# Hand-over from the attention input projections to attention: pacing of the background modulation GEMV, staging of the gate output, and staging of the first V load

A Trainium2 kernel in Tile, reviewed for correctness before it was run.

## The reference

~~~python
import jax, jax.numpy as jnp
from jax import lax
import numpy as np
D_MODEL = 2048
BATCH = 1
SEQ = 128
DEPTH = 2
DEC_BATCH = 1
DEC_SEQ = 512
PAST_LEN = 256
GRID_W = 64
N_MIXERS = 2
N_ATTN_LAYERS = (DEPTH + 1) // 2
N_LRU_LAYERS = DEPTH // 2
HEAD_DIM = 128
N_HEADS = D_MODEL // HEAD_DIM
N_KV_HEADS = N_HEADS // 4
Q_PER_KV = N_HEADS // N_KV_HEADS
ATTN_WIDTH = N_HEADS * HEAD_DIM
KV_WIDTH = N_KV_HEADS * HEAD_DIM
AXIS_DIM = HEAD_DIM // 2
ROPE_THETA = 10000.0
Q_BLOCK = 128
LRU_WIDTH = D_MODEL
LRU_BLOCKS = 8
LRU_BLOCK_DIM = LRU_WIDTH // LRU_BLOCKS
CONV_WIDTH = 4
CONV_LEFT = (CONV_WIDTH - 1) // 2
CONV_RIGHT = CONV_WIDTH - 1 - CONV_LEFT
RG_C = 8.0
EPS = 1e-6
kernel_name = 'hybrid_dit_gqa_rglru_step'
F32 = jnp.float32
def rms_norm(x, g):
    xf = x.astype(F32)
    y = xf * lax.rsqrt(jnp.mean(xf * xf, axis=-1, keepdims=True) + EPS)
    return (y * g.astype(F32)).astype(x.dtype)
def adaln(cond, w_mod, b_mod):
    m = jax.nn.silu(cond) @ w_mod + b_mod
    shift, scale, gate = jnp.split(m[:, None, :], 3, axis=-1)
    return shift, scale, gate
def axial_rope_tables(n):
    rows = n // GRID_W
    row = jnp.repeat(jnp.arange(rows, dtype=F32), GRID_W)
    col = jnp.tile(jnp.arange(GRID_W, dtype=F32), rows)
    inv = ROPE_THETA ** (-jnp.arange(0, AXIS_DIM, 2, dtype=F32) / AXIS_DIM)
    ar = row[:, None] * inv
    ac = col[:, None] * inv
    ang = jnp.concatenate([ar, ar, ac, ac], axis=-1)
    return jnp.cos(ang), jnp.sin(ang)
def rotate_half(u):
    h = u.shape[-1] // 2
    return jnp.concatenate([-u[..., h:], u[..., :h]], axis=-1)
def apply_axial_rope(x, cos, sin):
    rot = jnp.concatenate([rotate_half(x[..., :AXIS_DIM]), rotate_half(x[..., AXIS_DIM:])], axis=-1)
    out = x.astype(F32) * cos[None, :, None, :] + rot.astype(F32) * sin[None, :, None, :]
    return out.astype(x.dtype)
def blocked_attention(q, k, v):
    b, nq = q.shape[0], q.shape[1]
    nb = nq // Q_BLOCK
    qb = q.reshape(b, nb, Q_BLOCK, N_KV_HEADS, Q_PER_KV, HEAD_DIM).swapaxes(0, 1)
    scale = HEAD_DIM ** -0.5
    def one_block(qblk):
        s = jnp.einsum('bqkgd,bskd->bkgqs', qblk, k, preferred_element_type=F32) * scale
        p = jax.nn.softmax(s, axis=-1).astype(v.dtype)
        return jnp.einsum('bkgqs,bskd->bqkgd', p, v)
    o = lax.map(one_block, qb)
    return o.swapaxes(0, 1).reshape(b, nq, ATTN_WIDTH)
def attn_in(h, w_in, q_norm, k_norm):
    b, n, _ = h.shape
    p = h @ w_in
    q, k, v, g = jnp.split(p, [ATTN_WIDTH, ATTN_WIDTH + KV_WIDTH, ATTN_WIDTH + 2 * KV_WIDTH], axis=-1)
    q = rms_norm(q.reshape(b, n, N_HEADS, HEAD_DIM), q_norm)
    k = rms_norm(k.reshape(b, n, N_KV_HEADS, HEAD_DIM), k_norm)
    v = v.reshape(b, n, N_KV_HEADS, HEAD_DIM)
    return q, k, v, g
def attn_context(h, w_in, q_norm, k_norm, w_out):
    q, k, v, g = attn_in(h, w_in, q_norm, k_norm)
    o = blocked_attention(q, k, v)
    return (o * jax.nn.silu(g)) @ w_out, k, v
def attn_latent(h, ck, cv, w_in, q_norm, k_norm, w_out):
    q, k, v, g = attn_in(h, w_in, q_norm, k_norm)
    cos, sin = axial_rope_tables(h.shape[1])
    q = apply_axial_rope(q, cos, sin)
    k = apply_axial_rope(k, cos, sin)
    keys = jnp.concatenate([ck.astype(k.dtype), k], axis=1)
    vals = jnp.concatenate([cv.astype(v.dtype), v], axis=1)
    o = blocked_attention(q, keys, vals)
    return (o * jax.nn.silu(g)) @ w_out
def centred_depthwise_conv(x, w, b):
    n = x.shape[1]
    xp = jnp.pad(x, ((0, 0), (CONV_LEFT, CONV_RIGHT), (0, 0)))
    return sum((xp[:, j:j + n] * w[j] for j in range(CONV_WIDTH)), b)
def block_diag_linear(x, w, b):
    bsz, n, _ = x.shape
    y = jnp.einsum('bnhi,hij->bnhj', x.reshape(bsz, n, LRU_BLOCKS, LRU_BLOCK_DIM), w)
    return y.reshape(bsz, n, LRU_WIDTH) + b
def rglru_coeffs(x, w_a, b_a, w_x, b_x, lam):
    r = jax.nn.sigmoid(block_diag_linear(x, w_a, b_a).astype(F32))
    i = jax.nn.sigmoid(block_diag_linear(x, w_x, b_x).astype(F32))
    log_a = RG_C * r * jax.nn.log_sigmoid(lam.astype(F32))
    a = jnp.exp(log_a)
    mult = jnp.sqrt(-jnp.expm1(2.0 * log_a))
    return a, mult * i * x.astype(F32)
def _combine(e1, e2):
    a1, b1 = e1
    a2, b2 = e2
    return a1 * a2, a2 * b1 + b2
def linear_scan(a, b, h0, reverse):
    idx = -1 if reverse else 0
    b = b.at[:, idx].add(a[:, idx] * h0)
    _, h = lax.associative_scan(_combine, (a, b), axis=1, reverse=reverse)
    return h
def lru_mixer(h, h0_fwd, h0_bwd, w_in, conv_w, conv_b, w_a, b_a, w_x, b_x, lam, w_out):
    xb, gb = jnp.split(h @ w_in, 2, axis=-1)
    xb = centred_depthwise_conv(xb, conv_w, conv_b)
    hs = []
    finals = []
    for d, (h0, rev) in enumerate(((h0_fwd, False), (h0_bwd, True))):
        a, b = rglru_coeffs(xb, w_a[d], b_a[d], w_x[d], b_x[d], lam[d])
        hd = linear_scan(a, b, h0.astype(F32), rev)
        hs.append(hd)
        finals.append(hd[:, 0] if rev else hd[:, -1])
    y = (hs[0] + hs[1]).astype(h.dtype)
    out = (y * jax.nn.silu(gb)) @ w_out
    return out, jnp.stack(finals, axis=1).astype(h.dtype)
def setup_inputs(seed: int = 0) -> dict:
    key = jax.random.key(seed)
    ks = jax.random.split(key, 24)
    def nrm(k, shape, std):
        return std * jax.random.normal(k, shape, F32)
    a0 = jax.random.uniform(ks[22], (N_LRU_LAYERS, 2, LRU_WIDTH), F32, minval=0.9, maxval=0.999)
    s = a0 ** (1.0 / RG_C)
    lru_lambda = jnp.log(s) - jnp.log1p(-s)
    in_w = ATTN_WIDTH + 2 * KV_WIDTH + ATTN_WIDTH
    return {
        'x_prompt': nrm(ks[0], (BATCH, SEQ, D_MODEL), 1.0),
        'x_sample': nrm(ks[1], (DEC_BATCH, DEC_SEQ, D_MODEL), 1.0),
        'c': nrm(ks[2], (DEC_BATCH, D_MODEL), 1.0),
        'cache_k': nrm(ks[3], (DEC_BATCH, N_ATTN_LAYERS, PAST_LEN, N_KV_HEADS, HEAD_DIM), 1.0),
        'cache_v': nrm(ks[4], (DEC_BATCH, N_ATTN_LAYERS, PAST_LEN, N_KV_HEADS, HEAD_DIM), 1.0),
        'state_lru': nrm(ks[5], (DEC_BATCH, N_LRU_LAYERS, 2, LRU_WIDTH), 0.5),
        'c_ctx': nrm(ks[6], (D_MODEL,), 1.0),
        'w_mod': nrm(ks[7], (DEPTH, D_MODEL, 3 * D_MODEL), 0.5 * D_MODEL ** -0.5),
        'b_mod': nrm(ks[8], (DEPTH, 3 * D_MODEL), 0.01),
        'g_pre': 1.0 + nrm(ks[9], (DEPTH, D_MODEL), 0.05),
        'g_post': 1.0 + nrm(ks[10], (DEPTH, D_MODEL), 0.05),
        'w_in_attn': nrm(ks[11], (N_ATTN_LAYERS, D_MODEL, in_w), D_MODEL ** -0.5),
        'q_norm': 1.0 + nrm(ks[12], (N_ATTN_LAYERS, HEAD_DIM), 0.05),
        'k_norm': 1.0 + nrm(ks[13], (N_ATTN_LAYERS, HEAD_DIM), 0.05),
        'w_out_attn': nrm(ks[14], (N_ATTN_LAYERS, ATTN_WIDTH, D_MODEL), ATTN_WIDTH ** -0.5),
        'w_in_lru': nrm(ks[15], (N_LRU_LAYERS, D_MODEL, 2 * LRU_WIDTH), D_MODEL ** -0.5),
        'conv_w': nrm(ks[16], (N_LRU_LAYERS, CONV_WIDTH, LRU_WIDTH), CONV_WIDTH ** -0.5),
        'conv_b': nrm(ks[17], (N_LRU_LAYERS, LRU_WIDTH), 0.01),
        'w_rg_a': nrm(ks[18], (N_LRU_LAYERS, 2, LRU_BLOCKS, LRU_BLOCK_DIM, LRU_BLOCK_DIM), LRU_BLOCK_DIM ** -0.5),
        'b_rg_a': nrm(ks[19], (N_LRU_LAYERS, 2, LRU_WIDTH), 0.01),
        'w_rg_x': nrm(ks[20], (N_LRU_LAYERS, 2, LRU_BLOCKS, LRU_BLOCK_DIM, LRU_BLOCK_DIM), LRU_BLOCK_DIM ** -0.5),
        'b_rg_x': nrm(ks[21], (N_LRU_LAYERS, 2, LRU_WIDTH), 0.01),
        'lru_lambda': lru_lambda,
        'w_out_lru': nrm(ks[23], (N_LRU_LAYERS, LRU_WIDTH, D_MODEL), LRU_WIDTH ** -0.5),
    }
def reference(x_prompt, x_sample, c, cache_k, cache_v, state_lru, c_ctx, w_mod, b_mod, g_pre, g_post,
              w_in_attn, q_norm, k_norm, w_out_attn, w_in_lru, conv_w, conv_b,
              w_rg_a, b_rg_a, w_rg_x, b_rg_x, lru_lambda, w_out_lru):
    y_p = x_prompt
    y_s = x_sample
    new_k, new_v, new_h = [], [], []
    for l in range(DEPTH):
        j = l // N_MIXERS
        sh_c, sc_c, ga_c = adaln(c_ctx[None, :], w_mod[l], b_mod[l])
        sh_s, sc_s, ga_s = adaln(c, w_mod[l], b_mod[l])
        hp = rms_norm(y_p, g_pre[l]) * (1.0 + sc_c) + sh_c
        hs = rms_norm(y_s, g_pre[l]) * (1.0 + sc_s) + sh_s
        if l % N_MIXERS == 0:
            mp, kc, vc = attn_context(hp, w_in_attn[j], q_norm[j], k_norm[j], w_out_attn[j])
            ms = attn_latent(hs, cache_k[:, j], cache_v[:, j], w_in_attn[j], q_norm[j], k_norm[j], w_out_attn[j])
            new_k.append(kc)
            new_v.append(vc)
        else:
            zeros = jnp.zeros((hp.shape[0], LRU_WIDTH), F32)
            mp, fin = lru_mixer(hp, zeros, zeros, w_in_lru[j], conv_w[j], conv_b[j],
                                w_rg_a[j], b_rg_a[j], w_rg_x[j], b_rg_x[j], lru_lambda[j], w_out_lru[j])
            ms, _ = lru_mixer(hs, state_lru[:, j, 0], state_lru[:, j, 1], w_in_lru[j], conv_w[j], conv_b[j],
                              w_rg_a[j], b_rg_a[j], w_rg_x[j], b_rg_x[j], lru_lambda[j], w_out_lru[j])
            new_h.append(fin)
        y_p = y_p + ga_c * rms_norm(mp, g_post[l])
        y_s = y_s + ga_s * rms_norm(ms, g_post[l])
    new_cache_k = jnp.stack(new_k, axis=1)
    new_cache_v = jnp.stack(new_v, axis=1)
    new_state_lru = jnp.stack(new_h, axis=1)
    return (y_p, y_s, new_cache_k, new_cache_v, new_state_lru)
_drawn_inputs = setup_inputs
def setup_inputs(seed=0):
    import zlib
    import numpy as np
    out = dict(_drawn_inputs(seed))
    spreads = {}
    factors = {'g_post': 2.7, 'q_norm': 8.0, 'b_rg_a': 38.689, 'b_rg_x': 8.0}
    for name, (base, spread) in spreads.items():
        noise = np.random.default_rng([zlib.crc32(name.encode()), seed]).standard_normal(out[name].shape)
        drawn = base * np.exp(spread * noise) if base else spread * noise
        out[name] = __import__('jax').numpy.asarray(drawn.astype(out[name].dtype))
    for name, factor in factors.items():
        out[name] = (out[name] * factor).astype(out[name].dtype)
    return out
~~~

## The kernel before

This version passed the check below.

Parts that the change does not touch are left out, as marked.

~~~python
import math
from contextlib import ExitStack
import concourse.bass as bass
import concourse.tile as tile
from concourse import mybir
from concourse.masks import make_identity
from concourse._compat import with_exitstack
F32 = mybir.dt.float32
F32R = mybir.dt.float32r
BF16 = mybir.dt.bfloat16
AF = mybir.ActivationFunctionType
ALU = mybir.AluOpType
AX = mybir.AxisListType
PSUM = bass.MemoryType.PSUM
D = 2048
KT = 16
NL = 512
NP = 128
TW = 644
TH = TW // 2
PO = 514
TE = PO + NP
TOFF = [0, 128, 256, 384, PO]
PAIRS = [(0, 1), (2, 3), (4,)]
NH = 16
NKV = 4
HD = 128
EPS = 1e-6
QSCALE = HD ** -0.5
NORM = "dadad"
AHEAD = 3
QV = (1, 2, 3)
QO = (2, 2, 3)
PB = 4
# ... lines 35 to 37 left out
LAST = [[(0, 1)], [(2, 3), (4,)]]
@with_exitstack
def hybrid_step(ctx: ExitStack, tc: tile.TileContext, i, o):
    nc = tc.nc
    V, S, G, PE, SY = nc.vector, nc.scalar, nc.gpsimd, nc.tensor, nc.sync
    mult, add, sub = ALU.mult, ALU.add, ALU.subtract
    def pool(name, bufs, space=None, stack=None):
        kw = {} if space is None else {"space": space}
        return (stack or ctx).enter_context(
            tc.tile_pool(name=name, bufs=bufs, reuse_waits="tile", **kw))
    cst = pool("cst", 1)
    actp = pool("actp", 1)
    rawp = pool("rawp", 4)
    ring = pool("ring", 3)
    small = pool("small", 2)
    pss = ExitStack()
    ps = pool("psA", 2, PSUM, stack=pss)
    psG = pool("psG", 1, PSUM, stack=pss)
    g_s = [tc.dram_tile([128, TW], F32, name=f"g_s{h}") for h in range(NH)]
    q_s = tc.dram_tile([NL + NP, D], F32, name="q_s")
    k_s = tc.dram_tile([NL + NP, 512], F32, name="k_s")
    v_s = tc.dram_tile([NL + NP, 512], F32, name="v_s")
    x1_s = [tc.dram_tile([128, D], F32, name=f"x1_s{m}") for m in range(5)]
    y_s = [tc.dram_tile([128, TW], F32, name=f"y_s{k}") for k in range(KT)]
    def ps1():
        return ps.tile([128, 512], F32, name="p1", tag="p1")
    def psd():
        return ps.tile([128, 2, 512], F32, name="pd", tag="pd")
    hi = actp.tile([128, KT, TW], F32R, name="hi")
    lo = actp.tile([128, KT, TW], F32R, name="lo")
    for t in (hi, lo):
        for a, b in ((NL, PO), (TE, TW)):
            G.memset(t[:, :, a:b].bitcast(F32), 0.0)
    ident = cst.tile([128, 128], F32, name="ident")
    make_identity(nc, ident)
    ones = cst.tile([128, 128], F32R, name="ones")
    V.memset(ones.bitcast(F32), 1.0)
    sel = cst.tile([128, 2, 2], F32R, name="sel")
# ... lines 76 to 78 left out
    sel4 = cst.tile([128, 2], F32, name="sel4")
    V.tensor_reduce(sel4, ident.rearrange("p (j q) -> p q j", q=32)[:, :2], axis=AX.X, op=add)
    def load_cols(name, parts, n_cols=128):
        rows = cst.tile([128, 128], F32, name="vr", tag="vr", bufs=2)
# ... lines 83 to 89 left out
        t = cst.tile([128, n_cols], F32, name=name)
# ... lines 91 to 96 left out
    VD = load_cols("VD", [fold(i["c"][0]), fold(i["c_ctx"])], 32)
    cT = cst.tile([128, KT, 2], F32, name="cT")
    sg = small.tile([128, 32], F32, name="sg", tag="sg")
# ... lines 100 to 102 left out
    ce = cst.tile([128, 32], F32, name="ce")
    ct = cst.tile([128, 32], F32, name="ct")
    def lam_setup():
        lam = VC[:, 64:96]
        n = small.tile([128, 32], F32, name="ln", tag="l0")
        e = small.tile([128, 32], F32, name="le", tag="l1")
        w = small.tile([128, 32], F32, name="lw", tag="l2")
        p = small.tile([128, 32], F32, name="lp", tag="l3")
        V.tensor_scalar(n, lam, -1.0, None, op0=mult)
        V.tensor_tensor(n, n, lam, op=ALU.max)
        S.activation(e, n, AF.Exp, scale=-1.0)
        V.tensor_scalar(w, e, 2.0, None, op0=add)
        V.reciprocal(w, w)
# ... lines 116 to 126 left out
    def rstd_of(ss, n, count, tag):
        v = small.tile([128, n], F32, name="rv", tag=tag + "v")
        r = small.tile([128, n], F32, name="rr", tag=tag + "r")
        a = small.tile([128, n], F32, name="ra", tag=tag + "a")
# ... lines 131 to 138 left out
    shift = [cst.tile([128, KT, 2], F32, name=f"shift{l}") for l in range(2)]
    scale = [cst.tile([128, KT, 2], F32, name=f"scale{l}") for l in range(2)]
    def load_w(w, row0, nk, col0, n):
        raw = rawp.tile([128, 2048], F32, name="raw", tag="raw")
# ... lines 143 to 145 left out
    def split_w(src):
        n = src.shape[1]
        wh = ring.tile([128, 1024], F32R, name="wh", tag="wh")[:, :n]
        wl = ring.tile([128, 1024], F32R, name="wl", tag="wl")[:, :n]
# ... lines 150 to 157 left out
    def gemm_nat(w, col0, after=None, pairs=PAIRS):
        acc = [psd() for _ in pairs]
        for kb in range(4):
            raw = load_w(w, kb * 512, 4, col0, 512)
            for half in range(2):
                wh, wl = split_w(raw[:, half * 1024:half * 1024 + 1024])
                for (a, ms), k2 in [(x, y) for x in zip(acc, pairs) for y in range(2)]:
                    k = kb * 4 + half * 2 + k2
                    bh, bl = wh[:, k2 * 512:k2 * 512 + 512], wl[:, k2 * 512:k2 * 512 + 512]
# ... lines 167 to 169 left out
            if after:
                after()
        return acc
    def gemm_T_cols(outs, w, col0, t, after, first):
        for kb in range(2):
# ... lines 175 to 186 left out
            after()
    def gemm_T_part(acc, raw, k0):
        for half in range(2):
            wh, wl = split_w(raw[:, half * 1024:half * 1024 + 1024])
            for f in range(2):
                a = acc[f]
                for k4 in range(4):
                    k = k0 + half * 4 + k4
                    c = slice(k4 * 256 + f * 128, k4 * 256 + f * 128 + 128)
                    for h in range(2):
                        t = slice(h * TH, h * TH + TH)
                        mm3(a[:, h, :TH], wh[:, c], wl[:, c], hi[:, k, t], lo[:, k, t], k == 0, k == KT - 1)
    def gemm_T(w, col0, after=None):
        acc = [psd(), psd()]
        for kb in range(2):
            gemm_T_part(acc, load_w(w, kb * 1024, 8, col0, 256), kb * 8)
            if after:
                after()
        return acc
    w_in = i["w_in_attn"][0]
    xs = ExitStack()
    pa = pool("pa", 1, stack=xs)
    def x_rows(m):
        return i["x_sample"][0, m * 128:m * 128 + 128] if m < 4 else i["x_prompt"][0]
    xn = [pa.tile([128, D], F32, name=f"xn{m}") for m in range(5)]
    c32 = pa.tile([128, KT, 32], F32, name="c32")
    G.memset(c32, 0.0)
    G.tensor_copy(c32[:, :, :2], cT)
    vacc = [psG.tile([128, len(ms), 512], F32, name=f"pg{j}", tag=f"pg{j}") for j, ms in enumerate(PAIRS)]
    def load_x(m):
        ssx = small.tile([128, 1], F32, name="ssx", tag="ssx")
        junk = pa.tile([128, D], BF16, name="junk", tag="junk")
# ... lines 219 to 221 left out
    def gemv0(fb, kb, pm):
        raw = rawp.tile([128, 2048], F32, name="raw", tag="raw")
# ... lines 224 to 231 left out
    def row0(pm):
        row = pa.tile([128, 512], F32, name="row", tag="row", bufs=1)
        S.copy(row, pm)
        return row
    def cols0(fb, pm, row):
# ... lines 237 to 240 left out
        tmp = small.tile([128, 2, 2, 2], F32, name="mt", tag="mt")
        bm = VA[:, 32:64].rearrange("p (a k) -> p a k", a=2)[:, :, kt:kt + 2]
        V.tensor_tensor(tmp, pc.rearrange("p (a f c) -> p a f c", a=2, f=2),
                        bm.unsqueeze(3).to_broadcast([128, 2, 2, 2]), op=add)
        V.scalar_tensor_tensor(scale[0][:, kt:kt + 2], tmp[:, 1], 1.0,
                               VA[:, kt:kt + 2].unsqueeze(2).to_broadcast([128, 2, 2]), op0=add, op1=mult)
        V.tensor_copy(shift[0][:, kt:kt + 2], tmp[:, 0])
    def put(k, c, src, t):
        sc, sh = scale[0][:, k, c:c + 1], shift[0][:, k, c:c + 1]
        n = t.stop - t.start
        v = pa.tile([128, NL], F32, name="v", tag="v", bufs=2)
        S.activation(hi[:, k, t], src, AF.Identity, scale=sc, bias=sh)
        S.activation(v[:, :n], src, AF.Identity, scale=sc, bias=sh)
        V.tensor_tensor(lo[:, k, t], v[:, :n], hi[:, k, t].bitcast(F32), op=sub)
    def x_t(k):
# ... lines 256 to 259 left out
    def load_wv(fb):
        w = pa.tile([128, 1024], F32, name="wv", tag="wv", bufs=2)
# ... lines 262 to 270 left out
    VA = load_cols("VA", [fold2(i["g_pre"]), fold2(i["b_mod"])])
    with tc.manual_schedule():
        for m in range(5):
            SY.dma_start(xn[m], x_rows(m))
        for m in range(5):
            load_x(m)
        wv = None
        for n in range(9):
            now = n < 8
            if now:
                pm = ps.tile([128, 512], F32, name="pm", tag="pm", bufs=1)
                gemv0(n, 0, pm)
                wn = load_wv(n)
            if n:
                v_part(n - 1, 0, (0, 1), wv)
            if now:
                gemv0(n, 1, pm)
            if n:
                v_part(n - 1, 0, (2, 3), wv)
            if now:
                gemv0(n, 2, pm)
            if n:
                v_part(n - 1, 0, (4,), wv)
            if now:
                xt = [x_t(n * 2 + f) for f in range(2)]
                wn = split_w(wn)
                gemv0(n, 3, pm)
                row = row0(pm)
            if n:
                v_part(n - 1, 1, (0, 1), wv)
            if now:
                cols0(n, pm, row)
            if n:
                v_part(n - 1, 1, (2, 3, 4), wv)
            if now:
                for f in range(2):
                    put(n * 2 + f, 0, xt[f], slice(0, NL))
                p = ps1()
                for f in range(2):
                    PE.transpose(p[:, f * 128:f * 128 + 128], xn[4][:, (n * 2 + f) * 128:(n * 2 + f) * 128 + 128],
                                 ident)
                for f in range(2):
                    put(n * 2 + f, 1, p[:, f * 128:f * 128 + 128], slice(PO, TE))
                wv = wn
    VB = load_cols("VB", [fold2(i["conv_w"][0]), fold(i["conv_b"][0])], 80)
    VC = load_cols("VC", [fold2(i["b_rg_a"][0]), fold2(i["b_rg_x"][0]), fold2(i["lru_lambda"][0]),
                          fold2(i["state_lru"][0, 0])])
    xs.close()
    xs = ExitStack()
    pb = pool("pb", 1, stack=xs)
    def gemv():
        for part in range(2):
            for half in range(2):
                acc = [pb.tile([128, 1024], F32, name=f"ga{c}", tag=f"ga{c}") for c in range(2)]
                for kb in range(8):
                    w = rawp.tile([128, 2048], F32, name="raw", tag="raw")
                    w2 = w.rearrange("p (k n) -> p k n", k=2)
                    SY.dma_start(w2, i["w_mod"][1, kb * 256:kb * 256 + 256,
                                                part * D + half * 1024:part * D + half * 1024 + 1024]
                                 .rearrange("(k p) n -> p k n", p=128))
                    for k2 in range(2):
                        k = kb * 2 + k2
                        for c in range(2):
                            if k == 0:
                                V.tensor_scalar(acc[c], w2[:, k2], cT[:, k, c:c + 1], None, op0=mult)
                            else:
                                V.scalar_tensor_tensor(acc[c], w2[:, k2], cT[:, k, c:c + 1], acc[c],
                                                       op0=mult, op1=add)
                    yield
                pd_ = psd()
                for c in range(2):
                    ah, al = split_w(acc[c])
                    for j, x in enumerate((ah, al)):
                        for b in range(2):
                            PE.matmul(pd_[:2, b], sel[:, c], x[:, b * 512:b * 512 + 512], start=(c + j == 0),
                                      stop=(c + j == 2))
                row = pb.tile([2, 2, 512], F32, name="row", tag="row")
                S.copy(row, pd_[:2])
                for k in range(8):
                    PE.transpose(pd_[:, 0, 2 * k:2 * k + 2], row[:, k // 4, (k % 4) * 128:(k % 4) * 128 + 128],
                                 ident[:2, :2])
                kt = half * 8
                src = pd_[:, 0, :16].rearrange("p (k c) -> p c k", c=2)
                bcol = VA[:, 80 + part * 16 + kt:80 + part * 16 + kt + 8].unsqueeze(1).to_broadcast([128, 2, 8])
                if part == 0:
                    V.tensor_tensor(shift[1][:, kt:kt + 8].rearrange("p k c -> p c k"), src, bcol, op=add)
                else:
                    tmp = small.tile([128, 2, 8], F32, name="gt", tag="gt")
                    V.tensor_tensor(tmp, src, bcol, op=add)
                    gp = VA[:, 16 + kt:16 + kt + 8].unsqueeze(1).to_broadcast([128, 2, 8])
                    V.scalar_tensor_tensor(scale[1][:, kt:kt + 8].rearrange("p k c -> p c k"), tmp, 1.0,
                                           gp, op0=add, op1=mult)
    gv = gemv()
    credit = [0.0]
    def background():
        credit[0] += 32 / 36
        while credit[0] >= 1:
            credit[0] -= 1
            next(gv, None)
    tab = {}
    for nm in ("rope_cos", "rope_sin"):
        t = pb.tile([128, 4, 128], F32, name=nm)
        SY.dma_start(t, i[nm].rearrange("(m p) d -> p m d", p=128))
        tab[nm] = t
    gains, ropeC, ropeS = {}, {}, {}
    for nm in ("q", "k"):
        g = pb.tile([128, 128], F32, name=f"gain_{nm}")
        src = i[nm + "_norm"]
        SY.dma_start(g, src[0:1, :].to_broadcast([128, 128]))
        if nm == "q":
            V.tensor_scalar(g, g, QSCALE, None, op0=mult)
        gains[nm] = g
        C = pb.tile([128, 4, 128], F32, name=f"ropeC_{nm}")
        V.tensor_tensor(C, tab["rope_cos"], g.unsqueeze(1).to_broadcast([128, 4, 128]), op=mult)
        Sn = pb.tile([128, 4, 2, 2, 32], F32, name=f"ropeS_{nm}")
        s5 = tab["rope_sin"].rearrange("p m (a h e) -> p m a h e", a=2, h=2)
        g4 = g.rearrange("p (a h e) -> p a h e", a=2, h=2)
        for m in range(4):
            for h in range(2):
                V.tensor_tensor(Sn[:, m, :, h], s5[:, m, :, h], g4[:, :, 1 - h], op=mult)
        ropeC[nm], ropeS[nm] = C, Sn
    def norm_rope(acc, nm, dst, extra=None):
        for a, ms in zip(acc, PAIRS):
            n = len(ms)
            qf = pb.tile([128, 2, 512], F32, name="qf", tag="qf", bufs=2)
            qs = pb.tile([128, 2, 512], F32, name="qs", tag="qs", bufs=2)
            S.copy(qf[:, :n], a[:, :n])
            S.activation(qs[:, :n], a[:, :n], AF.Square)
            ss = small.tile([128, 8], F32, name="ss", tag="ss")
            nh = n * 4
            V.tensor_reduce(ss[:, :nh], qs[:, :n].rearrange("p m (h d) -> p (m h) d", d=128), axis=AX.X, op=add)
            r = rstd_of(ss[:, :nh], nh, HD, f"rq{n}")
            qv = qf[:, :n].rearrange("p m (h d) -> p (m h) d", d=128)
            V.tensor_tensor(qv, qv, r.unsqueeze(2).to_broadcast([128, nh, 128]), op=mult)
            if ms[0] < 4:
                t2 = pb.tile([128, 2, 512], F32, name="t2", tag="t2")
                for j, m in enumerate(ms):
                    q3 = qf[:, j].rearrange("p (h d) -> p h d", d=128)
                    V.tensor_tensor(qs[:, j].rearrange("p (h d) -> p h d", d=128), q3,
                                    ropeC[nm][:, m].unsqueeze(1).to_broadcast([128, 4, 128]), op=mult)
                    q5 = qf[:, j].rearrange("p (h a f e) -> p h a f e", h=4, a=2, f=2)
                    t5 = t2[:, j].rearrange("p (h a f e) -> p h a f e", h=4, a=2, f=2)
                    for f in range(2):
                        V.tensor_tensor(t5[:, :, :, f], q5[:, :, :, 1 - f],
                                        ropeS[nm][:, m, :, f].unsqueeze(1).to_broadcast([128, 4, 2, 32]), op=mult)
                V.tensor_tensor(qs, qs, t2, op=add)
            else:
                V.tensor_tensor(qs[:, 0].rearrange("p (h d) -> p h d", d=128),
                                qf[:, 0].rearrange("p (h d) -> p h d", d=128),
                                gains[nm].unsqueeze(1).to_broadcast([128, 4, 128]), op=mult)
                if extra is not None:
                    G.dma_start(extra, qs[:, 0])
            G.dma_start(dst[ms[0] * 128:ms[0] * 128 + n * 128].rearrange("(m p) n -> p m n", p=128), qs[:, :n])
    def g_evac(acc, gb):
        for f in range(2):
            th = pb.tile([128, 2, 512], F32, name="qs", tag="qs", bufs=2)
            gg = pb.tile([128, 2, 512], F32, name="qf", tag="qf", bufs=2)
            S.activation(th[:, :, :TH], acc[f][:, :, :TH], AF.Tanh, scale=0.5)
            V.scalar_tensor_tensor(gg[:, :, :TH], th[:, :, :TH], 1.0, acc[f][:, :, :TH], op0=add, op1=mult)
            G.dma_start(g_s[gb * 2 + f].rearrange("p (h t) -> p h t", h=2), gg[:, :, :TH])
    for a, ms in zip(vacc, PAIRS):
        n = len(ms)
        vf = pb.tile([128, 2, 512], F32, name="qf", tag="qf", bufs=2)
        (V.tensor_copy if ms[0] == 2 else S.copy)(vf[:, :n], a[:, :n])
        G.dma_start(v_s[ms[0] * 128:ms[0] * 128 + n * 128].rearrange("(m p) n -> p m n", p=128), vf[:, :n])
        if ms[0] == 4:
            G.dma_start(o["new_cache_v"], vf[:, 0])
    pss.close()
    ps = pool("ps", 4, PSUM, stack=pss)
    norm_rope(gemm_nat(w_in, 2048, background), "k", k_s, o["new_cache_k"])
    for n in range(4):
        norm_rope(gemm_nat(w_in, n * 512, background), "q", q_s[:, n * 512:n * 512 + 512])
    for gb in range(8):
        g_evac(gemm_T(w_in, 3072 + gb * 256, background), gb)
    for _ in gv:
        pass
    lam_setup()
    xs.close()
    pss.close()
    xs = ExitStack()
    pc_ = pool("pc", 1, stack=xs)
    psS = pool("psS", 2, PSUM, stack=xs)
    psH = pool("psH", 4, PSUM, stack=xs)
    def pst():
        return psS.tile([128, 2, 512], F32, name="sp", tag="sp")
    def psh():
        return psH.tile([128, 512], F32, name="ph", tag="ph")
    def attn_kv(j):
        c = slice(j * 128, j * 128 + 128)
        raw = rawp.tile([128, 2048], F32, name="raw", tag="raw")
        kx = raw[:, :896].rearrange("p (t d) -> p t d", d=128)
        vx = pc_.tile([128, 7, 128], F32, name="vx", tag="vx")
        for x, cache, scr in ((kx, "cache_k", k_s), (vx, "cache_v", v_s)):
            SY.dma_start(x[:, 0:2], i[cache][0, 0, :, j, :].rearrange("(t p) d -> p t d", p=128))
            SY.dma_start(x[:, 2:7], scr[:, c].rearrange("(t p) d -> p t d", p=128))
        kh = pc_.tile([128, 896], F32R, name="kh", tag="kh", bufs=2)
        kl = pc_.tile([128, 896], F32R, name="kl", tag="kl", bufs=2)
        for a, e in ((0, 4), (4, 7)):
            p = psh()
            n = (e - a) * 128
            for t in range(a, e):
                PE.transpose(p[:, (t - a) * 128:(t - a) * 128 + 128], kx[:, t], ident)
            d = slice(a * 128, e * 128)
            S.copy(kh[:, d], p[:, :n])
            V.tensor_tensor(kl[:, d], p[:, :n], kh[:, d].bitcast(F32), op=sub)
        return kh, kl, vx
    def attn_v(j):
        kh, kl, vx = kvs[j]
        vh = pc_.tile([128, 7, 128], F32R, name="vh", tag="vh")
        vl = pc_.tile([128, 7, 128], F32R, name="vl", tag="vl")
        S.copy(vh, vx)
        G.tensor_tensor(vl, vx, vh.bitcast(F32), op=sub)
        vs[j] = (vh, vl)
    def attn_q(h):
        raw = rawp.tile([128, 2048], F32, name="raw", tag="raw")
        qx = raw[:, :640].rearrange("p (t d) -> p t d", t=5)
        SY.dma_start(qx, q_s[:, h * 128:h * 128 + 128].rearrange("(t p) d -> p t d", p=128))
        gt = raw[:, 640:640 + TW]
        SY.dma_start(gt, g_s[h])
        qh = ring.tile([128, 1024], F32R, name="wh", tag="wh")
        ql = ring.tile([128, 1024], F32R, name="wl", tag="wl")
        qs_[h] = qh, ql, gt, raw[:, 640 + TW:640 + TW + 512], qx
    def attn_qt(h, a, e):
        qh, ql, _, _, qx = qs_[h]
        p = psh()
        for m in range(a, e):
            PE.transpose(p[:, (m - a) * 128:(m - a) * 128 + 128], qx[:, m], ident)
        d = slice(a * 128, e * 128)
        n = (e - a) * 128
        S.copy(qh[:, d], p[:, :n])
        V.tensor_tensor(ql[:, d], p[:, :n], qh[:, d].bitcast(F32), op=sub)
    def softmax(sv, n, P, eng):
        mx = small.tile([128, 2], F32, name="mx", tag="mx", bufs=4)
        sm = small.tile([128, 2], F32, name="sm", tag="sm", bufs=4)
        rs = small.tile([128, 2], F32, name="rs", tag="rs", bufs=4)
        V.tensor_reduce(mx[:, :n], sv, axis=AX.XY if n == 1 else AX.X, op=ALU.max, negate=True)
        for j in range(n):
            src, dst = (sv, P) if n == 1 else (sv[:, j], P[:, j])
            S.activation(dst, src, AF.Exp, bias=mx[:, j:j + 1], accum_out=sm[:, j:j + 1])
        V.reciprocal(rs[:, :n], sm[:, :n])
        for j in range(n):
            dst = P if n == 1 else P[:, j]
            if eng == "a":
                S.activation(dst, dst, AF.Copy, scale=rs[:, j:j + 1])
            elif eng == "p":
                G.tensor_scalar(dst, dst, rs[:, j:j + 1], None, op0=mult)
            else:
                V.tensor_scalar(dst, dst, rs[:, j:j + 1], None, op0=mult)
    kvs, vs, qs_, live = {}, {}, {}, {}
    def stage_s(it):
        h, m = it
        j = h // 4
        kh, kl = kvs[j][:2]
        qh, ql = qs_[h][:2]
        sp = pst()
        P = pc_.tile([128, 2, 384], F32, name="P", tag="P", bufs=PB)
        live[it] = P
        if m < 4:
            t = slice(m * 128, m * 128 + 128)
            for b in range(2):
                ks = slice(b * 384, b * 384 + 384)
                mm3(sp[:, b, :384], qh[:, t], ql[:, t], kh[:, ks], kl[:, ks], True, True)
            softmax(sp[:, :, :384], 1, P, NORM[m])
        else:
            for e in range(2):
                qh, ql = qs_[h - 1 + e][:2]
                mm3(sp[:, e, :128], qh[:, 512:640], ql[:, 512:640], kh[:, 768:896], kl[:, 768:896], True, True)
            softmax(sp[:, :, :128], 2, P[:, :, :128], NORM[4])
    pts = {}
    def stage_t(it):
        h, m = it
        P = live.pop(it)
        if m in (0, 2, 4):
            pts["h"] = pc_.tile([128, 6, 256], F32R, name="pth", tag="pth", bufs=2)
            pts["l"] = pc_.tile([128, 6, 256], F32R, name="ptl", tag="ptl", bufs=2)
        pth, ptl = pts["h"], pts["l"]
        if m < 4:
            qc = slice((m % 2) * 128, (m % 2) * 128 + 128)
            for b in range(2):
                pt = psh()
                for c in range(3):
                    PE.transpose(pt[:, c * 128:c * 128 + 128], P[:, b, c * 128:c * 128 + 128], ident)
                src = pt[:, :384].rearrange("p (c q) -> p c q", q=128)
                dh, dl = pth[:, b * 3:b * 3 + 3, qc], ptl[:, b * 3:b * 3 + 3, qc]
                S.copy(dh, src)
                V.tensor_tensor(dl, src, dh.bitcast(F32), op=sub)
        else:
            pt = psh()
            for e in range(2):
# ... lines 560 to 564 left out
    def stage_v(it, pth, ptl):
# ... lines 566 to 572 left out
        if m < 4:
            c = (m // 2) * 256
            for kt in range(6):
                mm3(po[:, c:c + 256], vh[:, kt], vl[:, kt], pth[:, kt], ptl[:, kt], kt == 0, kt == 5)
        else:
            mm3(po[:, :256], vh[:, 6], vl[:, 6], pth[:, 0], ptl[:, 0], True, True)
        if m < 3:
            return
        yv = qs_[h][3]
        if m == 3:
            V.scalar_tensor_tensor(yv, po, 0.5, qs_[h][2][:, :512], op0=mult, op1=mult)
            S.copy(hi[:, h, :512], yv)
            G.tensor_tensor(lo[:, h, :512], yv, hi[:, h, :512].bitcast(F32), op=sub)
        else:
            h0 = h - 1
            for e in range(2):
# ... lines 589 to 616 left out
    def step_q(n):
# ... lines 618 to 621 left out
        if nxt < NH:
            if m == 3 and h % 4 == 3:
                kvs[nxt // 4] = attn_kv(nxt // 4)
            q0, q1, q2 = QO if h % 2 else QV
            if m == q0:
                attn_q(nxt)
# ... lines 628 to 637 left out
    def gate_cols(l, ps_, Gs):
        for n in range(4):
            c0 = 2 * D + n * 512
            acc = gpool.tile([128, 2, 512], F32, name="ga", tag="ga")
            gp = gpool.tile([128, 512], F32, name="gp", tag="gp")
            SY.dma_start(gp, i["g_post"][l:l + 1, n * 512:n * 512 + 512].to_broadcast([128, 512]))
            G.memset(acc, 0.0)
            for c in range(2):
                SY.dma_start(acc[0:1, c], i["b_mod"][l:l + 1, c0:c0 + 512])
            for kb in range(4):
                raw = load_w(i["w_mod"][l], kb * 512, 4, c0, 512)
                for k4 in range(4):
                    for c in range(2):
                        V.scalar_tensor_tensor(acc[:, c], raw[:, k4 * 512:k4 * 512 + 512],
                                               cT[:, kb * 4 + k4, c:c + 1], acc[:, c], op0=mult, op1=add)
                yield
            Gc = ps_[0].tile([128, 2, 512], F32, name="Gc", tag="Gc", bufs=2)
            pg = psd()
            ah, al = split_w(acc.rearrange("p c n -> p (c n)"))
            for c in range(2):
                PE.matmul(pg[:, c], ones, ah[:, c * 512:c * 512 + 512], start=True, stop=False)
# ... lines 659 to 664 left out
    def out_proj(w, p, gc, Gs, finish, late=None, double=()):
        oG = p.tile([128, 5, D], F32, name="oG")
        ss = p.tile([128, 5, 4], F32, name="sso")
        rest = iter(())
        kb = [0]
        def after():
            kb[0] += 1
            for _ in range(2 if kb[0] in double else 1):
                next(gc, None)
            next(rest, None)
            if late:
                late(kb[0])
        for n in range(4):
            cs = slice(n * 512, n * 512 + 512)
            for grp in ([PAIRS] if n < 3 else LAST):
                acc = gemm_nat(w, n * 512, after, pairs=grp)
                drain(rest)
                Gc = Gs[n]
                for a, ms in zip(acc, grp):
                    k, c = len(ms), ms[0] // 4
                    V.tensor_tensor(oG[:, ms[0]:ms[0] + k, cs], a[:, :k],
# ... lines 686 to 691 left out
    def post_rstd(ms, ss):
        k = len(ms)
        st = small.tile([128, 2], F32, name="sst", tag="sst")
        V.tensor_reduce(st[:, :k], ss[:, ms[0]:ms[0] + k], axis=AX.X, op=add)
        return rstd_of(st[:, :k], k, D, f"ro{k}")
    def x1_tile(m, oG, r, j, src):
        raw = rawp.tile([128, 2048], F32, name="raw", tag="raw")
# ... lines 699 to 703 left out
    def finish0(grp, oG, ss):
        rs = [post_rstd(ms, ss) for ms in grp]
        for ms, r in zip(grp, rs):
            for j, m in enumerate(ms):
                xt = x1_tile(m, oG, r, j, x_rows(m))
                G.dma_start(x1_s[m], xt)
                sx = small.tile([128, 1], F32, name="sx", tag="sx")
# ... lines 711 to 715 left out
        for ms in grp:
# ... lines 717 to 719 left out
            for kb in range(KT // nk):
# ... lines 721 to 726 left out
                v = pd.tile([128, 8, 128], F32, name="v", tag="v", bufs=2)
                vv = v.rearrange("p (k j) t -> p k j t", k=nk)
                for k in range(nk):
                    kk = kb * nk + k
                    sc, sh = scale[1][:, kk, c:c + 1], shift[1][:, kk, c:c + 1]
                    if k * n * 2 >= 8:
                        S.activation(vv[:, k], pv[:, k], AF.Identity, scale=sc, bias=sh)
                    else:
                        V.tensor_scalar(vv[:, k], pv[:, k], sc, sh, op0=mult, op1=add)
                ks = slice(kb * nk, kb * nk + nk)
# ... lines 737 to 756 left out
    st = cst.tile([128, 2, KT], F32, name="st")
    def pad():
        xp = pe.tile([128, TW + 4], F32, name="xp", tag="xp")
        G.memset(xp[:, 0:1], 0.0)
        G.memset(xp[:, TW + 1:], 0.0)
        return xp
    def conv(xp, kt):
        xc = pe.tile([128, TW], F32, name="xc", tag="xc", bufs=3)
        V.tensor_scalar(xc, xp[:, 0:TW], VB[:, kt:kt + 1], VB[:, 64 + kt:65 + kt], op0=mult, op1=add)
        for j in range(1, 4):
            V.scalar_tensor_tensor(xc, xp[:, j:j + TW], VB[:, j * 16 + kt:j * 16 + kt + 1], xc,
                                   op0=mult, op1=add)
        xh = pe.tile([128, TW], F32R, name="xh", tag="xh", bufs=2)
        xl = pe.tile([128, TW], F32R, name="xl", tag="xl", bufs=2)
# ... lines 771 to 775 left out
    for blk in range(8):
# ... lines 777 to 779 left out
        if blk < NB1:
            p0 = p0s[blk]
            t2 = slice(256, TW)
            n2 = TW - 256
            px, pg = psd(), psd()
            gemm_T_cols([px[:, 0, :n2], px[:, 1, :n2]], w_l, blk * 256, t2, lambda: None, (True, True))
            for f in range(2):
                xp = pad()
                S.copy(xp[:, 1:257], p0[:, 0, f * 256:f * 256 + 256])
                S.copy(xp[:, 257:TW + 1], px[:, f, :n2])
                xcs.append(conv(xp, blk * 2 + f))
            gemm_T_cols([pg[:, 0, :n2], pg[:, 1, :n2]], w_l, D + blk * 256, t2, lambda: None, (True, True))
            for f in range(2):
                g = pe.tile([128, TW], F32, name="gb", tag="gb", bufs=3)
                for dst, src in ((g[:, :256], p0[:, 1, f * 256:f * 256 + 256]), (g[:, 256:], pg[:, f, :n2])):
                    S.activation(dst, src, AF.Tanh, scale=0.5)
                    V.scalar_tensor_tensor(dst, dst, 1.0, src, op0=add, op1=mult)
                gbs.append(g)
        else:
            acc = gemm_T(w_l, blk * 256)
            for f in range(2):
                xp = pad()
                S.copy(xp[:, 1:TW + 1].rearrange("p (h t) -> p h t", h=2), acc[f][:, :, :TH])
                xcs.append(conv(xp, blk * 2 + f))
            acc = gemm_T(w_l, D + blk * 256)
            for f in range(2):
                g = pe.tile([128, TW], F32, name="gb", tag="gb", bufs=3)
                g2 = g.rearrange("p (h t) -> p h t", h=2)
                S.activation(g2, acc[f][:, :, :TH], AF.Tanh, scale=0.5)
                V.scalar_tensor_tensor(g2, g2, 1.0, acc[f][:, :, :TH], op0=add, op1=mult)
                gbs.append(g)
        raw = rawp.tile([128, 2048], F32, name="raw", tag="raw")
# ... lines 812 to 816 left out
        for f in range(2):
            ft = blk * 2 + f
            gt = [pe.tile([128, 2, TW], F32, name=n_, tag=n_, bufs=b_)
                  for n_, b_ in (("R", 2), ("I", 2))]
            for d in range(2):
                for g in range(2):
                    a = psd()
                    wh, wl = wg[g]
                    for k in range(2):
                        c0 = (d * 2 + k) * 256 + f * 128
                        for h in range(2):
                            t = slice(h * TH, h * TH + TH)
                            mm3(a[:, h, :TH], wh[:, c0:c0 + 128], wl[:, c0:c0 + 128],
                                xcs[k][1][:, t], xcs[k][2][:, t], k == 0, k == 1)
                    bc = 32 * g + d * 16 + ft
                    S.activation(gt[g][:, d].rearrange("p (h t) -> p h t", h=2), a[:, :, :TH], AF.Sigmoid,
                                 bias=VC[:, bc:bc + 1])
            R, I = gt
            T = pe.tile([128, 2, TW], F32, name="T", tag="T", bufs=1)
            for d in range(2):
                S.activation(T[:, d], R[:, d], AF.Tanh, scale=ct[:, d * 16 + ft:d * 16 + ft + 1])
            for d in range(2):
                S.activation(R[:, d], R[:, d], AF.Exp, scale=ce[:, d * 16 + ft:d * 16 + ft + 1])
            V.scalar_tensor_tensor(T, R, 1.0, T, op0=add, op1=mult)
            V.tensor_scalar(R, T, -1.0, 1.0, op0=mult, op1=add)
            G.memset(R[:, :, NL:PO], 0.0)
            V.scalar_tensor_tensor(T, T, -2.0, T, op0=add, op1=mult)
            S.activation(T, T, AF.Sqrt, scale=-1.0)
            V.tensor_tensor(I, I, xcs[f][0].unsqueeze(1).to_broadcast([128, 2, TW]), op=mult)
            V.tensor_tensor(I, I, T, op=mult)
            G.memset(I[:, :, NL:PO], 0.0)
# ... lines 848 to 857 left out
    def final_state():
        p = psd()
        PE.transpose(p[:32, 0, :128], st.rearrange("p d k -> p (d k)"), ident)
        row = small.tile([32, 128], F32, name="grow", tag="grow")
        S.copy(row, p[:32, 0, :128])
        G.dma_start(o["new_state_lru"], row)
    def load_y(k):
        raw = rawp.tile([128, 2048], F32, name="raw", tag="raw")
# ... lines 866 to 874 left out
    def finish1(grp, oG, ss):
        rs = [post_rstd(ms, ss) for ms in grp]
        for ms, r in zip(grp, rs):
            for j, m in enumerate(ms):
                raw = rawp.tile([128, 2048], F32, name="raw", tag="raw")
                SY.dma_start(raw, x1_s[m])
                dst = o["y_sample"][m * 128:m * 128 + 128] if m < 4 else o["y_prompt"]
                nh = 2 if m >= 2 else 1
                for h in range(nh):
                    c = slice(h * D // nh, (h + 1) * D // nh)
                    V.scalar_tensor_tensor(raw[:, c], oG[:, m, c], r[:, j:j + 1], raw[:, c], op0=mult, op1=add)
                    (SY if m >= 2 else G).dma_start(dst[:, c], raw[:, c])
        yield
    def late(kb):
# ... lines 889 to 893 left out
_INS = ["x_prompt", "x_sample", "c", "cache_k", "cache_v", "state_lru", "c_ctx", "w_mod", "b_mod", "g_pre",
        "g_post", "w_in_attn", "q_norm", "k_norm", "w_out_attn", "w_in_lru", "conv_w", "conv_b", "w_rg_a",
        "b_rg_a", "w_rg_x", "b_rg_x", "lru_lambda", "w_out_lru"]
_OUTS = {"y_prompt": (NP, D), "y_sample": (NL, D), "new_cache_k": (NP, 512), "new_cache_v": (NP, 512),
# ... lines 898 to 909 left out
def kernel(**inputs):
# ... lines 911 to 916 left out
    ins = {n: nc.dram_tensor(n, a.shape, mybir.dt.from_np(a.dtype), kind="ExternalInput").ap()
           for n, a in arrays.items()}
    outs = {n: nc.dram_tensor(n, s, F32, kind="ExternalOutput").ap() for n, s in _OUTS.items()}
# ... lines 920 to 926 left out
~~~

## The change

The change shortens the hand-over from the projection phase to attention, where pool `pc` takes over after pool `pb` closes. The layer-1 modulation GEMV is paced faster, so that its last reduction runs inside the final gate GEMM instead of after it. The gate tiles are evaluated in place in one `rawp` slot rather than in two `pb` tiles. The first KV group loads its V rows beside K in the same `rawp` tile, so that this load need not wait for `pc` space.

~~~diff
--- before.py
+++ after.py
@@ -362,9 +362,9 @@
                                            gp, op0=add, op1=mult)
     gv = gemv()
     credit = [0.0]
     def background():
-        credit[0] += 32 / 36
+        credit[0] += 32 / 33
         while credit[0] >= 1:
             credit[0] -= 1
             next(gv, None)
     tab = {}
@@ -422,13 +422,12 @@
                     G.dma_start(extra, qs[:, 0])
             G.dma_start(dst[ms[0] * 128:ms[0] * 128 + n * 128].rearrange("(m p) n -> p m n", p=128), qs[:, :n])
     def g_evac(acc, gb):
         for f in range(2):
-            th = pb.tile([128, 2, 512], F32, name="qs", tag="qs", bufs=2)
-            gg = pb.tile([128, 2, 512], F32, name="qf", tag="qf", bufs=2)
-            S.activation(th[:, :, :TH], acc[f][:, :, :TH], AF.Tanh, scale=0.5)
-            V.scalar_tensor_tensor(gg[:, :, :TH], th[:, :, :TH], 1.0, acc[f][:, :, :TH], op0=add, op1=mult)
-            G.dma_start(g_s[gb * 2 + f].rearrange("p (h t) -> p h t", h=2), gg[:, :, :TH])
+            gg = rawp.tile([128, 2048], F32, name="raw", tag="raw")[:, :TW].rearrange("p (h t) -> p h t", h=2)
+            S.activation(gg, acc[f][:, :, :TH], AF.Tanh, scale=0.5)
+            V.scalar_tensor_tensor(gg, gg, 1.0, acc[f][:, :, :TH], op0=add, op1=mult)
+            G.dma_start(g_s[gb * 2 + f].rearrange("p (h t) -> p h t", h=2), gg)
     for a, ms in zip(vacc, PAIRS):
         n = len(ms)
         vf = pb.tile([128, 2, 512], F32, name="qf", tag="qf", bufs=2)
         (V.tensor_copy if ms[0] == 2 else S.copy)(vf[:, :n], a[:, :n])
@@ -458,9 +457,12 @@
     def attn_kv(j):
         c = slice(j * 128, j * 128 + 128)
         raw = rawp.tile([128, 2048], F32, name="raw", tag="raw")
         kx = raw[:, :896].rearrange("p (t d) -> p t d", d=128)
-        vx = pc_.tile([128, 7, 128], F32, name="vx", tag="vx")
+        if j == 0:
+            vx = raw[:, 896:1792].rearrange("p (t d) -> p t d", d=128)
+        else:
+            vx = pc_.tile([128, 7, 128], F32, name="vx", tag="vx")
         for x, cache, scr in ((kx, "cache_k", k_s), (vx, "cache_v", v_s)):
             SY.dma_start(x[:, 0:2], i[cache][0, 0, :, j, :].rearrange("(t p) d -> p t d", p=128))
             SY.dma_start(x[:, 2:7], scr[:, c].rearrange("(t p) d -> p t d", p=128))
         kh = pc_.tile([128, 896], F32R, name="kh", tag="kh", bufs=2)
~~~

## The check

The check is the build for the chip, then a run in the instruction-level simulator with its race detector on. The run must end, and the outputs must be finite and agree with the reference within bounds. The ways it can end:

A. it passes
B. a data race: two accesses to the same memory (SBUF, PSUM or DRAM) that nothing orders, a PSUM bank conflict among them
C. a semaphore race: a wait that different increments can meet, or an increment or clear that is not ordered with a wait and can change what the wait sees
D. deadlock or hang: instructions wait on each other for ever, whether the build finds the cycle, the simulator stops, or the run times out
E. NaN or inf turns up in an output or on the way
F. wrong values: finite, but they differ from the reference by more than the check allows
G. a read of memory that was never written or still holds another tile's data, or an access out of bounds
H. the build refuses the kernel: no space, an operand or instruction that the hardware rules do not allow, or a check of the builder such as low-precision accumulation
I. the chip stops the program with an error

## The review, before the run

**Raw slots in `g_evac` (4 buffers).** Each `gg` is now a `rawp` tile, first written by `S.activation(gg, ...)` once the accumulator is complete.
- - The order of the tag per gate block is weight 0, GEMV weights, weight 1, GEMV weights, `gg` f0, `gg` f1, then the next block's weights; the last two blocks have fewer GEMV weights.
- `gg` f0 needs the accumulator, which needs only weight tiles earlier in that order.
- In code order every weight tile is consumed by `split_w` or the GEMV's vector ops before the next allocation. At most one or two raw tiles are live against four slots.
- No tile waits on a later one, so there is no slot cycle. The cost is that the next block's weight prefetch queues behind the two `gg` tiles, which affects time only.

**Reuse while a store is in flight.** `G.dma_start(g_s[...], gg)` reads the raw slot, and a later `SY.dma_start` from `load_w` overwrites it. Tile counts the DMA as an accessor, so the release waits for it. `finish1` already stores from raw tiles on the same queue.

**Shapes and in-place use.** `[:, :TW].rearrange("p (h t) -> p h t", h=2)` gives [128, 2, 322], equal to `acc[f][:, :, :TH]` and to the view of `g_s`.
- The activation writes all 644 columns, and the store reads exactly those.
- The vector op has one SBUF and one PSUM input. It overwrites `gg` at the element it reads, so the arithmetic is unchanged.

**GEMV pacing.** There are 20 background calls in the five `gemm_nat` and 16 in the eight `gemm_T`, 36 in all. The generator yields 32 times, and its four reductions run on advances 9, 17, 25 and 33.
- At 32/33 per call these fall on calls 10, 18, 26 and 35. Before, the last one fell in `for _ in gv`.
- Calls 10 and 18 lie inside `gemm_nat`: three live `pd` accumulators plus the GEMV's `pd_` make 4 of 4 buffers.
- Calls 26 and 35 lie inside `gemm_T`: two plus one make 3.
- Four buffers of two banks are exactly the eight PSUM banks. `pd_` has its own pair, so its `start` flags cannot clear an open GEMM group.
- Call 35 comes after the first half of block 7. Block 6's accumulators are already evacuated in code order, so a buffer frees without needing block 7.
- The loop after the gate blocks still drains the generator, so float rounding of `credit` cannot drop a step. `scale[1]` and `shift[1]` are complete before layer 1.
- `ga0`, `ga1`, `row` and the ring tiles are used as before.

**`vx` for `j == 0`.** `raw[:, 896:1792]` is 896 columns, 7×128, disjoint from `kx` and inside 2048. The DMAs write tiles 0:2 and 2:7 of both views, so nothing read is unwritten. Both sources, the cache and `k_s`/`v_s`, are unchanged.

**Lifetime of that raw tile.** This deserves the least trust, because the place that calls `attn_v(0)` is not shown.
- The tile now lives until `S.copy(vh, vx)` and `G.tensor_tensor(vl, vx, ...)`.
- The raw order is KV 0, Q 0, Q 1, Q 2, Q 3. Q 0 and Q 1 stay live through the pair's `m == 4` stage, so with Q 2 all four slots may be held.
- Only Q 3 needs the KV slot. With nine steps per head pair and `QV[0] = 1`, Q 3 is requested near step 10.
- The first `stage_v` product needs `vs[0]`. It belongs to head 0 and, with `AHEAD = 3`, comes around step 4 to 6. `attn_v(0)` therefore precedes Q 3 and the slot returns in time.

**Pool `pc`.** Tag `vx` now first appears at `j == 1`. New tags appear late in other pools too (`st` in `cst`), so this is allowed. Its single buffer is used as before for groups 1 to 3, and space does not grow.

**DRAM ordering and numerics.** The `g_s` write in `g_evac` and the read in `attn_q` remain tracked through DRAM tiles. Every formula and dtype is the same.

A 0.94, B 0.01, C 0.005, D 0.025, E 0.003, F 0.005, G 0.005, H 0.005, I 0.002
Forecast: A.

## The result

The version passed the check. It also gave the right result on a Trainium2 chip.

## An earlier try

An earlier version of this change deadlocked:

~~~text
DeadlockException: Deadlock detected!
Tile raw_5848 (needed by I-5849, InstDMACopy from kernel.py::486) is waiting for a slot of tag 'raw' (without tag= or offset=, a tile's tag is its name) of pool 'rawp' (bufs=4); all of that tag's slots are held by raw_5290, raw_5460, raw_5658, raw_5720.
Tile vh_5971 (needed by I-5973, InstTensorCopy from kernel.py::480) is waiting for a slot of tag 'vh' (without tag= or offset=, a tile's tag is its name) of pool 'pc' (bufs=1); all of that tag's slots are held by vh_5211.
If the tiles on a line above must be live at the same time, raise bufs= for their tag or give some of them another tag.
  line 919, in kernel: with tile.TileContext(nc) as tc:
~~~

From that version to this one:

~~~diff
--- before.py
+++ after.py
@@ -357,19 +357,19 @@
                 else:
                     tmp = small.tile([128, 2, 8], F32, name="gt", tag="gt")
                     V.tensor_tensor(tmp, src, bcol, op=add)
                     gp = VA[:, 16 + kt:16 + kt + 8].unsqueeze(1).to_broadcast([128, 2, 8])
                     V.scalar_tensor_tensor(scale[1][:, kt:kt + 8].rearrange("p k c -> p c k"), tmp, 1.0,
                                            gp, op0=add, op1=mult)
     gv = gemv()
     credit = [0.0]
     def background():
-        credit[0] += 32 / 36
+        credit[0] += 32 / 33
         while credit[0] >= 1:
             credit[0] -= 1
             next(gv, None)
     tab = {}
     for nm in ("rope_cos", "rope_sin"):
         t = pb.tile([128, 4, 128], F32, name=nm)
         SY.dma_start(t, i[nm].rearrange("(m p) d -> p m d", p=128))
         tab[nm] = t
     gains, ropeC, ropeS = {}, {}, {}
@@ -452,19 +452,22 @@
     psH = pool("psH", 4, PSUM, stack=xs)
     def pst():
         return psS.tile([128, 2, 512], F32, name="sp", tag="sp")
     def psh():
         return psH.tile([128, 512], F32, name="ph", tag="ph")
     def attn_kv(j):
         c = slice(j * 128, j * 128 + 128)
         raw = rawp.tile([128, 2048], F32, name="raw", tag="raw")
         kx = raw[:, :896].rearrange("p (t d) -> p t d", d=128)
-        vx = raw[:, 896:1792].rearrange("p (t d) -> p t d", d=128)
+        if j == 0:
+            vx = raw[:, 896:1792].rearrange("p (t d) -> p t d", d=128)
+        else:
+            vx = pc_.tile([128, 7, 128], F32, name="vx", tag="vx")
         for x, cache, scr in ((kx, "cache_k", k_s), (vx, "cache_v", v_s)):
             SY.dma_start(x[:, 0:2], i[cache][0, 0, :, j, :].rearrange("(t p) d -> p t d", p=128))
             SY.dma_start(x[:, 2:7], scr[:, c].rearrange("(t p) d -> p t d", p=128))
         kh = pc_.tile([128, 896], F32R, name="kh", tag="kh", bufs=2)
         kl = pc_.tile([128, 896], F32R, name="kl", tag="kl", bufs=2)
         for a, e in ((0, 4), (4, 7)):
             p = psh()
             n = (e - a) * 128
             for t in range(a, e):
~~~

## Which parts matter

Each of these was run through the same check:

- the change without its part at lines 366 to 366 (from `credit[0] += 32 / 36`) of the kernel before: passed the check
- the change without its part at lines 426 to 430 (from `th = pb.tile([128, 2, 512], F32, name="qs", tag="qs", bufs=2)`) of the kernel before: passed the check
- the change without its part at lines 462 to 462 (from `vx = pc_.tile([128, 7, 128], F32, name="vx", tag="vx")`) of the kernel before: passed the check

## Why

**V rows in the raw tile, and why only for group 0.** This is the place that could break, and an earlier try did break here. That try used `vx = raw[:, 896:1792]...` for every group.

The message's line numbers can be counted from the diff. Line 480 is `S.copy(vh, vx)` in `attn_v`, and line 486 is `SY.dma_start(qx, ...)` in `attn_q`. The two waiters are therefore a Q load and a V copy.

By instruction number, the Q load (I-5849) comes before the V copy (I-5973) in the code. All four raw holders were made earlier than the tile that the Q load wants. The holder of the `vh` slot, `vh_5211`, is older still.

The visible schedule suggests which tiles held the slots, with the definition of `nxt` left out and taken as `h + 1`. Q of the next head is requested at `m == 2` of the odd head. The next KV tile follows at `m == 3` under `h % 4 == 3`, and the second Q of the new pair at `m == 1` of the even head. The raw order is then: two Q tiles of the old pair, the new pair's first Q, the new KV, and the new pair's second Q as the fifth request. This matches the four holders and one waiter, but it remains an inference.

In that try the KV tile stayed held at least until `S.copy(vh, vx)` had read it, and that copy needed the only `vh` slot. The slot was still held for the previous group's V, which `stage_v` reads. The old pair's Q tiles are held until the pair's output uses `qs_[h][2]` and `qs_[h][3]`. On this reading, work later in the code than the Q load had to free every raw slot. The step that closes the cycle lies in left-out lines.

With `if j == 0:` the later groups put V in `pc_.tile(..., tag="vx")`. Their raw tile then holds only K and is free once the `attn_kv` transposes have read it, so on the same reading the second Q gets that slot.

Group 0 has no previous `vh` holder, so its copy does not wait for a `vh` slot. By the review's count its raw order is KV 0, Q 0, Q 1, Q 2, and Q 3 is the first request that needs one of these slots back.

The runs isolate this. The try differs from the passing version in the pacing and in `attn_kv`. The passing change without its pacing part also passed, so pacing was not the cure and the `j == 0` split was.

**Gate tiles in `rawp`.** Each `gg` needs an accumulator whose weight tiles come earlier in the raw order, and nothing earlier waits for `gg`. The store `G.dma_start(g_s[...], gg)` is a tracked reader of the slot before a later `load_w` can take it. The multiply reads and writes `gg` at the same elements. A `gg` first written before its GEMM's weight loads would have kept a raw slot from those loads (not run).

**Pacing.** There are 5×4 + 8×2 = 36 calls. At 32/33 each, the 33rd advance, which runs the last reduction, falls on call 35, in the first half of the last gate block. There two accumulators and `pd_` need three of four `pd` buffers, with the block before already evacuated in code order. At calls 10 and 18, inside `gemm_nat`, three accumulators and `pd_` need all four. A fifth live buffer would have had no bank pair, since four two-bank buffers fill PSUM. The loop `for _ in gv` still drains any remainder.

The change without any one of its three parts also passed, so no part repairs another. Whether the change is faster is not shown.

## On a chip

The version gave the right result on a chip, so values are settled for that run. Under the Trainium skill's "DMA: Bandwidth & Descriptors", placing two DMAs on the same queue or engine does not order one that reads what the other wrote; a wait on the first one's completion semaphore does. The `g_s` store and its later load therefore rest on the tracked waits, and no chip timing is shown.

## The review in hindsight

The forecast was right, and the deciding step was "Only Q 3 needs the KV slot", followed by placing `attn_v(0)` before that request. It named the raw tile's lifetime as the place deserving least trust, which is where the earlier try deadlocked. The pacing count, with the last reduction on call 35, also holds.

There is one gap. The review never said why the raw placement is limited to `j == 0`. It wrote of tag `vx` "Its single buffer is used as before for groups 1 to 3". The single-buffer `vh` tag, which ties a later group's V copy to the previous group's `stage_v`, was in the printed `attn_v` and would have pointed to the condition as a guard against a cycle.

## What to carry to other kernels

When a tile is moved into a shared ring, find its last reader and ask what that reader itself waits for. A copy into a single-buffer tag can hold the ring slot until the previous trip's consumers are done. Count the ring's live tiles separately for the first trip and for later trips, because the first finds the single buffer free and the later ones may not. If all holders are freed only by work that comes after the next request in code order, suspect a deadlock.
